# A change to a kernel

A Trainium2 kernel in Tile. Each change is traced through the code before it is run; then its result is given, and at the end why.

## The inputs

From the reference program:

~~~python
D_MODEL = 1024
BATCH = 1
SEQ = 256
DEPTH = 2
GRID_W = 64
CTX_LEN = 256
EPS = 1e-6
NEG_INF = -1e30
POOL_GROUPS = 4
POOL_GROUP_DIM = 128
POOL_DIM = POOL_GROUPS * POOL_GROUP_DIM
POOL_WINDOWS = (2, 4, 8, 16)
HEAD_DIM = 64
N_HEADS = 8
N_KV_HEADS = 2
GQA_GROUP = N_HEADS // N_KV_HEADS
Q_DIM = N_HEADS * HEAD_DIM
KV_DIM = N_KV_HEADS * HEAD_DIM
AB_IN_DIM = POOL_DIM + Q_DIM + 2 * KV_DIM
AB_OUT_DIM = POOL_DIM + Q_DIM
WINDOW = 128
BLOCK = 128
ROPE_THETA = 10000.0
GDN_HEADS = 8
GDN_HEAD_DIM = 128
GDN_DIM = GDN_HEADS * GDN_HEAD_DIM
CONV_K = 5
CHUNK = 64
GDN_IN_DIM = 4 * GDN_DIM + 4 * GDN_HEADS
D_FF = 2816
N_EXPERTS = 8
TOP_K = 2
D_EXPERT = 3584
kernel_name = 'hybrid_pool_swa_gdn_moe_dit'
_drawn_inputs = setup_inputs
def setup_inputs(seed: int = 0) -> dict:
    key = jax.random.key(seed)
    ks = jax.random.split(key, 40)
    f32 = jnp.float32
    D = D_MODEL
    def nrm(i, shape, scale):
        return jax.random.normal(ks[i], shape, f32) * scale
    def gain(i, n):
        return 1.0 + 0.05 * jax.random.normal(ks[i], (n,), f32)
    dt = jnp.exp(jax.random.uniform(ks[27], (2, GDN_HEADS), f32, minval=math.log(1e-3), maxval=math.log(1e-1)))
    dt_bias = dt + jnp.log(-jnp.expm1(-dt))
    return {
        'x': nrm(0, (BATCH, SEQ, D), 1.0),
        'c': nrm(1, (BATCH, D), 1.0),
        'ctx': nrm(2, (BATCH, CTX_LEN, D), 1.0),
        'c_ctx': nrm(3, (D,), 1.0),
        'l0_mod_w': nrm(4, (D, 6 * D), 0.5 * D ** -0.5),
        'l0_mod_b': nrm(5, (6 * D,), 0.02),
        'l0_mix_pre': gain(6, D),
        'l0_mix_post': gain(7, D),
        'l0_ffn_pre': gain(8, D),
        'l0_ffn_post': gain(9, D),
        'l0_w_in': nrm(10, (D, AB_IN_DIM), D ** -0.5),
        'l0_pool_w': nrm(11, (POOL_GROUPS, POOL_GROUP_DIM, POOL_GROUP_DIM), POOL_GROUP_DIM ** -0.5),
        'l0_pool_scale': gain(12, POOL_DIM),
        'l0_sinks': nrm(13, (N_HEADS,), 0.5),
        'l0_w_out': nrm(14, (AB_OUT_DIM, D), AB_OUT_DIM ** -0.5),
        'l0_ffn_w1': nrm(15, (D, D_FF), D ** -0.5),
        'l0_ffn_w3': nrm(16, (D, D_FF), D ** -0.5),
        'l0_ffn_w2': nrm(17, (D_FF, D), D_FF ** -0.5),
        'l1_mod_w': nrm(18, (D, 6 * D), 0.5 * D ** -0.5),
        'l1_mod_b': nrm(19, (6 * D,), 0.02),
        'l1_mix_pre': gain(20, D),
        'l1_mix_post': gain(21, D),
        'l1_ffn_pre': gain(22, D),
        'l1_ffn_post': gain(23, D),
        'l1_w_in': nrm(24, (D, GDN_IN_DIM), D ** -0.5),
        'l1_conv_w': nrm(25, (CONV_K, 3 * GDN_DIM), CONV_K ** -0.5),
        'l1_a_log': jnp.log(jax.random.uniform(ks[26], (2, GDN_HEADS), f32, minval=1.0, maxval=16.0)),
        'l1_dt_bias': dt_bias,
        'l1_out_norm': gain(28, GDN_HEAD_DIM),
        'l1_w_out': nrm(29, (GDN_DIM, D), GDN_DIM ** -0.5),
        'l1_router': nrm(30, (D, N_EXPERTS), D ** -0.5),
        'l1_moe_w1': nrm(31, (N_EXPERTS, D, D_EXPERT), D ** -0.5),
        'l1_moe_w3': nrm(32, (N_EXPERTS, D, D_EXPERT), D ** -0.5),
        'l1_moe_w2': nrm(33, (N_EXPERTS, D_EXPERT, D), D_EXPERT ** -0.5),
    }
def setup_inputs(seed=0):
    import zlib
    import numpy as np
    out = dict(_drawn_inputs(seed))
    spreads = {}
    factors = {'l0_sinks': 8.0, 'l1_mix_post': 2.87, 'l1_ffn_post': 4.36, 'l1_out_norm': 2.668}
    for name, (base, spread) in spreads.items():
        noise = np.random.default_rng([zlib.crc32(name.encode()), seed]).standard_normal(out[name].shape)
        drawn = base * np.exp(spread * noise) if base else spread * noise
        out[name] = jnp.asarray(drawn.astype(out[name].dtype))
    for name, factor in factors.items():
        out[name] = (out[name] * factor).astype(out[name].dtype)
    return out
~~~

## The kernel

This version passes the check below. Parts that the changes do not touch are left out, as marked.

~~~python
import math
from contextlib import ExitStack
import numpy as np
import concourse.bass as bass
import concourse.tile as tile
from concourse import mybir
from concourse._compat import with_exitstack
F32 = mybir.dt.float32
F32R = mybir.dt.float32r
I32 = mybir.dt.int32
BF16 = mybir.dt.bfloat16
AF = mybir.ActivationFunctionType
OP = mybir.AluOpType
AX = mybir.AxisListType
P = 128
D = 1024
KD = D // P
SEQ = 256
# ... lines 19 to 22 left out
NE = 8
FE = 3584
NCH = FE // 512
HD = 128
NH = 8
BIG = 1e30
CAP = 128
SMALL = 64
NSM = 4
NLEAD = 3
NW = 28
NU = 10
# ... lines 35 to 46 left out
_CONST_COLS = {}
def _constants():
# ... lines 49 to 65 left out
    cols, at = [], 0
# ... lines 67 to 72 left out
def _mixer_constants():
# ... lines 74 to 76 left out
    pos = [(t // 64).astype(np.float32), (t % 64).astype(np.float32)]
# ... lines 78 to 99 left out
def _layout(i):
# ... lines 101 to 127 left out
    for h0 in range(0, NH, 2):
        for c in (1, 2, 0, 3):
            for h in (h0, h0 + 1):
                at = c * NH * HD + h * HD
# ... lines 132 to 147 left out
class Ctx:
    pass
@with_exitstack
def trunk(ctx, tc, I, out, dbg=None, stop=None):
    nc = tc.nc
    dbg = dbg or {}
    V, S, G, TE = nc.vector, nc.scalar, nc.gpsimd, nc.tensor
# ... lines 155 to 157 left out
    wp = ctx.enter_context(tc.tile_pool(name="wp", bufs=3))
# ... lines 159 to 161 left out
    def psA():
        return pa.tile([P, 512], F32, tag="A", name="psA")
    def psB():
        return pb.tile([P, 512], F32, tag="B", name="psB")
    def f(ap):
        return ap.bitcast(F32)
# ... lines 168 to 174 left out
    def C(name):
        at, n = _CONST_COLS[name]
        return cst[:, at:at + n]
    ident = C("ident")
# ... lines 179 to 199 left out
    def load(src, pool=None):
# ... lines 201 to 203 left out
    def split_w(src, n=1024):
        both_ = wp.tile([P, 2, n], F32R, tag="w", name="w")
        hi, lo = both_[:, 0], both_[:, 1]
        S.activation(hi, src, AF.Copy)
        V.tensor_sub(lo, src, f(hi))
        return hi, lo
    def mm3w(ps, ah, al, bh, bl, start, stop):
        TE.matmul(ps, ah, bh, start=start, stop=False)
        TE.matmul(ps, al, bh, start=False, stop=False)
        TE.matmul(ps, ah, bl, start=False, stop=stop)
    def mm3(ps, ah, al, bh, bl, start, stop):
        TE.matmul(ps, ah, bh, start=start, stop=False)
        TE.matmul(ps, ah, bl, start=False, stop=False)
        TE.matmul(ps, al, bh, start=False, stop=stop)
# ... lines 218 to 226 left out
        S.activation(r, ss, AF.Ln, bias=eps, scale=scale)
        S.activation(r, r, AF.Exp, scale=-0.5)
# ... lines 229 to 242 left out
    def to_hT(xns, r, ab, ps_of, name):
        A, B = ab
        both_ = hp.tile([P, KD, 2, SEQ], F32R, tag="hx", name=name + "x")
# ... lines 246 to 265 left out
    def post_begin(ps, grow, ss, w2, junk_of=None):
        junk = (junk_of or w2)()
        S.activation(junk, ps, AF.Square, accum_out=ss)
# ... lines 269 to 286 left out
    hp = ctx.enter_context(tc.tile_pool(name="hp", bufs=2))
# ... lines 288 to 292 left out
    S.activation(ce, cT, AF.Exp, scale=-1.0)
    V.tensor_scalar(ce, ce, 1.0, None, op0=OP.add)
# ... lines 295 to 302 left out
    def hT_tiles(n=T):
        hi, lo = [], []
        for i in range(2):
            both_ = hp.tile([P, 2, KD // 2, n], F32R, tag="hx", name="hh")
# ... lines 307 to 331 left out
    gq = gqs.enter_context(tc.tile_pool(name="gq", bufs=2))
# ... lines 333 to 339 left out
    for t in range(4):
        src = I["x"] if t < 2 else I["ctx"]
# ... lines 342 to 353 left out
    def mod_begin(l, j, load=load, raws=None):
        vec = j // 2
        raws = raws or mod_load(l, j, load)
        ps = psB()
# ... lines 358 to 369 left out
    def mod_end(begun_):
        l, j, pt = begun_
        vec, half = j // 2, j % 2
        if vec in (2, 5):
            post = w2()
            src = I[l + "_post"][vec // 3:vec // 3 + 1, half * 512:(half + 1) * 512]
# ... lines 376 to 383 left out
        else:
# ... lines 385 to 391 left out
            if vec in (1, 4):
# ... lines 393 to 395 left out
                ks = slice(half * 4, (half + 1) * 4)
# ... lines 397 to 416 left out
    with ExitStack() as mx:
# ... lines 418 to 577 left out
        def read(qt):
# ... lines 579 to 582 left out
            for kt in range(nt):
# ... lines 584 to 595 left out
                at = (k0 // P + kt) * P
# ... lines 597 to 669 left out
    def ffn(half, acc_of, up_of, load, fill=lambda s: None):
        hi, hilo = hid["f", half][0], wide["f", half]
        acc = {}
        def up(s):
            g_ = w2()
            for b in range(2):
                raw = load(I["ffn13"][2 * s + b])
                hs = w2()
                for i in range(2):
                    ps2 = up_of()
                    wh, wl = split_w(raw[:, i * 1024:(i + 1) * 1024])
                    for k in range(KD):
                        c = slice(k * P, (k + 1) * P)
                        if k < KD - 1:
                            TE.matmul(ps2, wh[:, c], hilo[:, k], start=k == 0, stop=False)
                        TE.matmul(ps2[:, 0:SEQ], wl[:, c], hi[:, k], start=False, stop=False)
                        if k == KD - 1:
                            TE.matmul(ps2, wh[:, c], hilo[:, k], start=False, stop=True)
                    h_ = hs[:, i * SEQ:(i + 1) * SEQ]
                    S.activation(h_, ps2[:, SEQ:], AF.Copy)
                    V.tensor_add(h_, h_, ps2[:, 0:SEQ])
                ps = hs
                gs = g_[:, b * SEQ:(b + 1) * SEQ]
                sg = w2()[:, :SEQ]
                if half:
                    S.activation(sg, ps[:, :SEQ], AF.Silu)
                else:
                    S.activation(sg, ps[:, :SEQ], AF.Tanh, scale=0.5)
                    V.scalar_tensor_tensor(sg, sg, 1.0, ps[:, :SEQ], op0=OP.add, op1=OP.mult)
                V.tensor_mul(gs, sg, ps[:, SEQ:])
                yield True
            gh = gq.tile([P, 512], F32R, tag="gh", name="gh")
            gl = gq.tile([P, 512], F32R, tag="gl", name="gl")
            if half:
                S.activation(gh, g_, AF.Copy)
                V.tensor_sub(gl, g_, f(gh))
            else:
                S.activation(gh, g_, AF.Copy, scale=0.5)
                V.scalar_tensor_tensor(gl, g_, 0.5, f(gh), op0=OP.mult, op1=OP.subtract)
            parts.append((gh, gl))
        def down(s):
            raw = load(I["ffn2"][s])
            gh, gl = parts.pop(0)
            if not acc:
                for t in range(2):
                    for n in range(2):
                        acc[t, n] = acc_of()
            for q in range(2):
                fb = 2 * s + q
                wh, wl = split_w(raw[:, q * 1024:(q + 1) * 1024])
                for t in range(2):
                    for n in range(2):
                        tt = slice(q * SEQ + t * P, q * SEQ + (t + 1) * P)
                        c = slice(n * 512, (n + 1) * 512)
                        mm3w(acc[t, n], gh[:, tt], gl[:, tt], wh[:, c], wl[:, c], fb == 0, fb == FFB - 1)
            yield True
# ... lines 726 to 746 left out
    for _ in to_hT([xnf[2], xnf[3]], 1, AB["l0", 1], psB, "f"):
# ... lines 748 to 772 left out
        for g_ in gens:
            yield from g_
    flow((ffn(1, psA, psB, slab0, fill), 1))
    down = ffn(0, psB, psA, load)
    flow((stream_hT(1, psA), 1), (down, R0), lead=True)
    l0.close()
    l1 = ExitStack()
    lp = l1.enter_context(tc.tile_pool(name="lp", bufs=1, reuse_waits="tile", side="right"))
    up = l1.enter_context(tc.tile_pool(name="up", bufs=NU, reuse_waits="tile", side="right"))
    xp = l1.enter_context(tc.tile_pool(name="xp", bufs=NP, reuse_waits="tile", side="right"))
# ... lines 783 to 786 left out
    def u2():
        return up.tile([P, 512], F32, tag="u2", name="u2")
# ... lines 789 to 799 left out
    V.tensor_scalar(onorm, onorm, 0.5, None, op0=OP.mult)
# ... lines 801 to 813 left out
    def col(i):
        return slice(i * P, (i + 1) * P)
    def decays(half):
        jh, jl = hid["j", half]
        ps = psA()
# ... lines 819 to 824 left out
        ps = psA()
# ... lines 826 to 838 left out
        S.activation(sgn, sgn, AF.Exp, scale=-1.0)
        S.activation(sgn, sgn, AF.Ln, bias=1.0)
# ... lines 841 to 847 left out
        ps = psA()
# ... lines 849 to 867 left out
    def blocks(p_, c, half, ps_of):
        jh, jl = hid["j", half]
        raw = load(I["w_qkvz"][p_, c])
        ps = ps_of()
        for h in range(2):
            wh, wl = split_w(raw[:, h * 1024:(h + 1) * 1024])
# ... lines 874 to 878 left out
        for ps in blocks(p_, c, half, ps_of):
# ... lines 880 to 892 left out
        S.activation(th, o, AF.Tanh, scale=0.5)
        V.scalar_tensor_tensor(o, th, 1.0, o, op0=OP.add, op1=OP.mult)
        ps = ps_of()
# ... lines 896 to 906 left out
    def turned(src, ps_of, dst):
        ps = ps_of()
# ... lines 909 to 912 left out
    def staggered(gens, lag):
        active, at = [], 0
# ... lines 915 to 971 left out
        ps = psA()
# ... lines 973 to 978 left out
    def scores(u):
        g = decay[u.half]
        h0 = 2 * u.p
        u.P, u.QK = [], []
        for t in range(2):
# ... lines 984 to 992 left out
            def masked(dst, op):
                for d in range(2):
                    sg = 1 - 2 * d
# ... lines 996 to 1006 left out
            kk = psA()
# ... lines 1008 to 1011 left out
    def read_scores(u):
        for t in range(2):
            kk = psA()
# ... lines 1015 to 1019 left out
    def eliminate(us):
# ... lines 1021 to 1032 left out
        Y = w2()
# ... lines 1034 to 1052 left out
    def inverse(u, t):
        Pt = u.P[t].rearrange("p (s i) -> p s i", s=4)
        Ye = u2()
        for d in range(2):
            src = u.Y[t][d]
            src = (src[:, :, ::-1] if d == 0 else src)[:, :, None, :].to_broadcast([P, 2, 8, 16])
# ... lines 1059 to 1063 left out
        ps = psA()
# ... lines 1065 to 1069 left out
        ps = mm_heads(lambda i: Po[:, col(i)], lambda i: X[:, col(i)])
# ... lines 1071 to 1079 left out
        ps = psA()
# ... lines 1081 to 1088 left out
        ps = psA()
# ... lines 1090 to 1096 left out
        ps = psA()
# ... lines 1098 to 1105 left out
    def scan(u):
# ... lines 1107 to 1113 left out
        for step in range(2):
# ... lines 1115 to 1128 left out
            last = lat and step == 1
# ... lines 1130 to 1136 left out
            if lat:
# ... lines 1138 to 1142 left out
                for d in range(2):
                    ot = u.o[:, 256 * tt[d]:256 * tt[d] + 256]
                    src = ps5[:, 256 * d:256 * d + 256]
# ... lines 1146 to 1149 left out
                    for h in range(2):
                        V.scalar_tensor_tensor(ot[:, col(h)], ps4[:, col(2 * d + h)], g.eg[:, d, tt[d], h0 + h:h0 + h + 1],
                                               ot[:, col(h)], op0=OP.mult, op1=OP.add)
            if not last:
                if step == 0:
                    ps = psA()
                    for i in range(4):
                        TE.transpose(ps[:, col(i)], u.kT[:, col(i)], ident)
                    kr = u2()
                    S.activation(kr, ps, AF.Copy)
                ps3 = mm_heads(lambda i: kr[:, ht(*tile_(i))], lambda i: vs[:, col(i)])
                sn = w2()
                if st is None:
                    S.activation(sn, ps3, AF.Copy)
                else:
                    for i in range(4):
                        h, t = tile_(i)
                        V.scalar_tensor_tensor(sn[:, col(i)], st[:, col(i)], g.cd[:, i // 2, t, h0 + h:h0 + h + 1],
                                               ps3[:, col(i)], op0=OP.mult, op1=OP.add)
# ... lines 1169 to 1172 left out
    def gated(u):
# ... lines 1174 to 1179 left out
        if not yhl:
            both_ = hp.tile([P, 2, KD, SEQ], F32R, tag="hx", name="yh")
            yhl.extend(both_[:, i] for i in range(2))
        yh, yl = yhl
        yield True
        on = u2()
        ps = psA()
        for t in range(2):
            for h in range(2):
                i = 2 * t + h
                S.activation(on[:, col(i)], u.o[:, col(i)], AF.Copy, scale=ss[:, i:i + 1])
                TE.transpose(ps[:, ht(h, t)], on[:, col(i)], ident)
        y = u2()
        V.scalar_tensor_tensor(y, ps, onorm, u.gate, op0=OP.mult, op1=OP.mult)
# ... lines 1194 to 1197 left out
    def front(us, cond):
        yield from until(cond)
        for u in us:
            yield from until(lambda: u.kT is not None)
            yield from scores(u)
        yield from eliminate(us)
        for u in us:
            u.step = 1
    def back(us):
        a, b = us
        yield from until(lambda: a.step and b.step)
        def inv(u):
            u.T = {}
            u.step = 2
            yield from both(inverse(u, 0), inverse(u, 1))
            u.step = 3
        def rest(u):
            yield from until(lambda: u.vr is not None)
            if u.half == 0:
                yield from until(lambda: u.qT is not None)
                yield from read_scores(u)
            yield from scan(u)
            u.step = 4
            if u.half == 0:
                yield from until(lambda: u.gate is not None)
                yield from gated(u)
            u.step = 5
        yield from inv(a)
        yield from both(inv(b), rest(a))
        yield from rest(b)
    def quad(i, half):
        us = []
        for p_ in (2 * i, 2 * i + 1):
            u = Ctx()
            u.p, u.half = p_, half
            u.kT = u.vr = u.qT = u.gate = None
            u.step = 0
            u.home = dict(k=w2, P=w2, QK=w2)
            us.append(u)
# ... lines 1237 to 1243 left out
    def pipe(gens):
        yield from staggered(gens, LAG)
        ended.append(True)
# ... lines 1247 to 1250 left out
    for u in r0:
        u.may_start = u.may_go = lambda: 0 in decay
        u.may_end = lambda: r0[0].step >= W0
    for u in q0:
        u.home = dict(k=w2, P=x2, QK=w2)
    r1[0].home = dict(k=g2("gh"), P=g2("gl"), QK=x2)
    r1[1].home = dict(k=g2("gh"), P=x2, QK=x2 if NP > 5 else w2)
    for u in r1:
        u.may_start = lambda: q1[1].step >= W1
        u.may_go = lambda: r0[0].step >= W2
        u.may_end = lambda: r1[0].step >= W3
    parts = [project(us, us[0].half, psB if us[0].half == 0 else psA) for us in (q0, q1, r0, r1)]
    todo = []
    for part in ORDER.split():
        at = 2 * "kvqg".index(part[0])
        todo += parts[int(part[1])][at:at + 2]
    acc = {}
    A1, B1 = AB["l1", 1]
    def turned_logits(ps, src, first, last):
        tr = psA()
        for j in range(4):
            TE.transpose(tr[:, col(j)], src[:, col(j)], ident)
# ... lines 1273 to 1275 left out
        for j in range(4):
            TE.matmul(ps[:, 0:NE], T_[:, col(j)], rgain[:, (0 if first else 4) + j, :], start=first and j == 0,
                      stop=last and j == 3)
    def old_logits():
        V.tensor_mul(rgain, router, A1[:, :, 0:1].to_broadcast([P, KD, NE]))
        ps = psA()
        for k in range(KD):
            TE.matmul(ps[:, 0:NE], B1[:, k, 0:1].to_broadcast([P, P]), router[:, k, :], start=k == 0, stop=k == KD - 1)
        V.tensor_copy(rshift, ps[:, 0:NE])
        yield True
        for t in range(2):
            ps = psB()
            for n in range(2):
                for _ in turned_logits(ps, xt[t][:, n * 512:(n + 1) * 512], n == 0, n == 1):
                    pass
                yield True
            V.tensor_copy(lgold[:, t], ps[:, 0:NE])
    def output():
        yield from gates()
        yield from old_logits()
        yield from until(lambda: ended)
        for t in range(2):
            for n in range(2):
                acc[t, n] = psB()
        for s in range(4):
            yield from until(lambda: (r0 + r1)[s].step >= 5)
            raw = load(I["w_out1"][s])
            w = [split_w(raw[:, q * 1024:(q + 1) * 1024]) for q in range(2)]
            def product(t, n, q):
                k = 2 * s + q
                c = slice(n * 512, (n + 1) * 512)
                mm3w(acc[t, n], yhl[0][:, k, col(t)], yhl[1][:, k, col(t)], w[q][0][:, c], w[q][1][:, c],
# ... lines 1308 to 1320 left out
    flow((after(front(q0, lambda: True), back(q0), back(q1), back(r0), back(r1)), lambda: (RC, RC2)[0 in decay]),
         (after(decays(1), front(q1, lambda: q0[0].step >= F0), front(r0, lambda: q1[0].step >= F1),
                front(r1, lambda: r0[0].step >= F2)), lambda: (RF, RF2)[0 in decay]),
         (pipe(todo), lambda: (RP, RP2)[0 in decay]),
         (after(down, stream_hT(0, psB), decays(0)), RD),
         (after(until(lambda: 0 in decay and r0[0].step >= M0), output()), RO))
    l1.close()
    gqs.close()
    if stop == "l1":
        wk.close()
        return
    rw2 = ctx.enter_context(tc.tile_pool(name="rw2", bufs=NR, reuse_waits="tile", side="right"))
    turn = [0]
    spare = {}
    def slab(src):
        turn[0] += 1
        if turn[0] in spare:
            t = spare[turn[0]]()
            nc.sync.dma_start(t, src)
            return t
        return load(src, rw2)
    def split_slab(src):
        hi = rawp.tile([P, 2048], F32R, tag="raw", name="whi")
        lo = wp.tile([P, 2048], F32R, tag="w", name="wlo")
        S.activation(hi, src, AF.Copy)
        V.tensor_sub(lo, src, f(hi))
        return hi, lo
    raw2 = hp.tile([P, 2, 2048], F32, tag="hx", name="raw")
    for j, tag in enumerate(("hh", "hl")):
        spare[1 + j] = lambda j=j: raw2[:, j]
        spare[NR + 3 + j] = lambda tag=tag: mo.tile([P, 2048], F32, tag=tag, name="raw")
    region = ExitStack()
    region.enter_context(tc.manual_schedule(engines={mybir.EngineType.DVE, mybir.EngineType.Activation,
                                                     mybir.EngineType.PE}))
    raws0 = [slab(I[n][0, 0, 0]) for n in ("moe1", "moe3")]
    ready = [split_w(raws0[0][:, 0:1024])]
    grow = rows["l1", 2, 0]
    y = [Ctx(), Ctx()]
    def gained(t, n):
        S.activation(y[t].junk[n], acc[t, n], AF.Square, accum_out=y[t].ss[:, n:n + 1])
# ... lines 1361 to 1367 left out
        V.scalar_tensor_tensor(xs, y[t].tmp[n], y[t].r2, xs, op0=OP.mult, op1=OP.add)
# ... lines 1369 to 1371 left out
    for t in range(2):
# ... lines 1373 to 1376 left out
        y[t].lg = psB()
        y[t].turned = [turned_logits(y[t].lg, y[t].tmp[n], n == 0, n == 1) for n in range(2)]
# ... lines 1379 to 1382 left out
    for n in range(2):
        next(a.turned[n])
    next(a.turned[0], None)
# ... lines 1386 to 1390 left out
    ready.append(split_w(raws0[1][:, 0:1024]))
    next(b.turned[0])
    next(a.turned[1], None)
    next(b.turned[1])
    squares(0)
    for n in range(2):
        next(b.turned[n], None)
# ... lines 1398 to 1401 left out
    wk.close()
    mo = ctx.enter_context(tc.tile_pool(name="mo", bufs=1, reuse_waits="tile"))
    tm = ctx.enter_context(tc.tile_pool(name="tm", bufs=4, reuse_waits="tile"))
    def m2():
        return tm.tile([P, 512], F32, tag="m2", name="m2")
    lg = mo.tile([P, 2, NE], F32, name="lg")
    yacc = []
    xnh = mo.tile([P, 2, D], F32R, name="xnh")
    xnl = mo.tile([P, 2, D], F32R, name="xnl")
    def normed(t):
        for n in range(2):
            s = slice(n * 512, (n + 1) * 512)
            xn = m2()
            V.tensor_scalar(xn, xt[t][:, s], y[t].r3, None, op0=OP.mult)
            S.activation(xnh[:, t, s], xn, AF.Copy)
            y[t].xn = getattr(y[t], "xn", []) + [xn]
    def lows(t, n):
        s = slice(n * 512, (n + 1) * 512)
# ... lines 1420 to 1425 left out
    rank = mo.tile([P, 2, NE], F32, name="rank")
    picked = mo.tile([P, 2, NE], BF16, name="picked")
    def ranks(t):
        hf = mo.tile([P, SEQ], F32, tag="hf", name="hf", bufs=2)
        more, same = (hf[:, i * NE * NE:(i + 1) * NE * NE].rearrange("p (e j) -> p e j", e=NE) for i in range(2))
        other = lg[:, t, None, :].to_broadcast([P, NE, NE])
        mine = lg[:, t, :, None].to_broadcast([P, NE, NE])
        V.tensor_tensor(same, other, mine, op=OP.is_equal)
        V.tensor_tensor(more, other, mine, op=OP.is_gt)
# ... lines 1435 to 1448 left out
    ps = psB()
# ... lines 1450 to 1454 left out
    pos = mo.tile([P, 2, NE], F32, name="pos")
    V.scalar_tensor_tensor(pos, picked, -4096.0, ps[:, 0:2 * NE].rearrange("p (t e) -> p t e", t=2),
                           op0=OP.mult, op1=OP.add)
    most = mo.tile([P, 1], F32, name="most")
    dump("pos", pos)
    iota = C("iota")
    comb = mo.tile([P, 2, NE], F32, name="comb")
    most_i = mo.tile([P, 1], I32, name="most_i")
    totals = ps
    def gains():
        ohs = []
        for r in range(2):
            oh_ = mo.tile([P, 2, NE], F32, name=f"oh{r}")
            V.tensor_scalar(oh_, rank, float(r), None, op0=OP.is_equal)
            ohs.append(oh_)
        v0 = mo.tile([P, 2], F32, name="v0")
        V.tensor_reduce(v0, lg, axis=AX.X, op=OP.max)
        V.tensor_mul(lg, lg, ohs[1])
        e2 = mo.tile([P, 2], F32, name="e2")
        V.tensor_reduce(e2, lg, axis=AX.X, op=OP.add)
        V.tensor_sub(e2, e2, v0)
        S.activation(e2, e2, AF.Exp)
        g1 = mo.tile([P, 2], F32, name="g1")
        V.tensor_scalar(g1, e2, 1.0, None, op0=OP.add)
        V.reciprocal(g1, g1)
        V.tensor_mul(e2, e2, g1)
        V.tensor_mul(comb, ohs[0], g1[:, :, None].to_broadcast([P, 2, NE]))
        V.tensor_mul(ohs[1], ohs[1], e2[:, :, None].to_broadcast([P, 2, NE]))
        V.tensor_add(comb, comb, ohs[1])
        dump("comb", comb)
    nq = NE - 1
    perm = mo.tile([P, nq, nq], F32, name="perm")
    over = mo.tile([P, NE], F32, name="over")
    index = mo.tile([P, nq], I32, name="index")
    pos_s = mo.tile([P, 2, nq], F32, name="pos_s")
    comb_s = mo.tile([P, 2, nq], F32, name="comb_s")
    fold = mo.tile([P, SMALL], F32, name="fold")
    def square(tile_):
        return tile_[:, :nq * nq].rearrange("p (a b) -> p a b", a=nq)
    def sort():
        key = mo.tile([P, SEQ], F32, tag="hf", name="hf", bufs=2)
        tmp = mo.tile([P, SEQ], F32, tag="hf", name="hf", bufs=2)
        numbers = iota[:, 1:NE]
        keys, ranks_ = key[:, 0:nq], key[:, NE:NE + nq]
        V.scalar_tensor_tensor(keys, totals[:, 2 * NE + 1:3 * NE], float(NE), numbers, op0=OP.mult, op1=OP.add)
        V.tensor_tensor(square(tmp), keys[:, None, :].to_broadcast([P, nq, nq]),
                        keys[:, :, None].to_broadcast([P, nq, nq]), op=OP.is_lt)
        V.tensor_reduce(ranks_, square(tmp), axis=AX.X, op=OP.add)
        V.tensor_tensor(perm, ranks_[:, None, :].to_broadcast([P, nq, nq]),
                        iota[:, 0:nq, None].to_broadcast([P, nq, nq]), op=OP.is_equal)
        V.tensor_mul(square(tmp), perm, numbers[:, None, :].to_broadcast([P, nq, nq]))
        V.tensor_reduce(key[:, 2 * NE:2 * NE + nq], square(tmp), axis=AX.X, op=OP.add)
        V.tensor_copy(index, key[:, 2 * NE:2 * NE + nq])
        for src, dst in ((pos, pos_s), (comb, comb_s)):
            for t in range(2):
                V.tensor_mul(square(tmp), perm, src[:, t, None, 1:NE].to_broadcast([P, nq, nq]))
                V.tensor_reduce(dst[:, t], square(tmp), axis=AX.X, op=OP.add)
        V.tensor_scalar(over[:, 0:1], eps, 0.0, None, op0=OP.mult)
        V.tensor_scalar(over[:, 1:NE], ranks_, float(NSM), float(CAP - SMALL), op0=OP.is_lt, op1=OP.mult)
        V.tensor_add(key[:, 4 * NE:5 * NE], over, totals[:, 2 * NE:3 * NE])
        V.tensor_reduce(most, key[:, 4 * NE:5 * NE], axis=AX.X, op=OP.max)
        V.tensor_copy(most_i, most)
        V.tensor_add(fold, ident[:, 0:SMALL], ident[:, SMALL:2 * SMALL])
    def gathered(k, rhs, n, dst):
        ps = psA()
        for xn in (xnh, xnl):
# ... lines 1521 to 1545 stand in the diff
    def route_small(x):
        oh = mo.tile([P, 2, NSM, 2, SMALL], F32R, name="ohs")
        for e in range(NSM):
            for t in range(2):
                V.tensor_scalar(oh[:, t, e], iota[:, None, 0:SMALL].to_broadcast([P, 2, SMALL]), -4096.0,
# ... lines 1551 to 1656 stand in the diff
            if not yacc:
                yacc_ = mo.tile([P, 2, D], F32, tag="hh", name="yacc")
                yacc.extend(yacc_[:, t] for t in range(2))
            for n in range(2):
                s = slice(n * 512, (n + 1) * 512)
                S.activation(yh_[:, s], y[n], AF.Copy)
                V.tensor_sub(yl_[:, s], y[n], f(yh_[:, s]))
            yield
            for t in range(2):
                for n in range(2):
                    s = slice(n * 512, (n + 1) * 512)
# ... lines 1668 to 1684 stand in the diff
    region.close()
    expert(lambda n, c, s: I[n][0, c, s], large[0], lambda t: comb[:, t, 0:1], True)
    small = []
    oTs = mo.tile([P, NSM, 2, P], F32R, name="oTs")
    xs_ = hp.tile([P, KD, NSM, P], F32R, tag="hx", name="xs")
    def sorted_experts():
        for at in range(nq):
            number = nc.values_load(index[0:1, at:at + 1], engines=[mybir.EngineType.SP], min_val=1, max_val=NE - 1)
            def w(n, c, s, number=number):
                return I[n][bass.ds(number, 1), c, s].rearrange("o p f -> (o p) f")
            if at < NSM:
                into = Ctx()
                into.small = True
                into.x = lambda k, at=at: xs_[:, k, at, :]
                into.oT = lambda t, at=at: oTs[:, at, t]
                small.append(into)
            else:
                into = large[at - NSM + 1]
            expert(w, into, lambda t, at=at: comb_s[:, t, at:at + 1])
    def units():
        for c in range(NLEAD):
            yield large[0], c
        ls = [(i, c) for i in range(NE - NSM) for c in range(NCH)][NLEAD:]
        for i in range(NSM):
            for c in range(NCH):
                yield small[i], c
# ... lines 1711 to 1761 stand in the diff
            one = mo.tile([P, 2, 2], F32, name="one")
            for t in range(2):
                V.scalar_tensor_tensor(one[:, t, 0:1], pos[:, t, bass.ds(e, 1)], -float(CAP), over[:, bass.ds(e, 1)],
                                       op0=OP.add, op1=OP.add)
            V.tensor_copy(one[:, :, 1:2], comb[:, :, bass.ds(e, 1)])
            into = Ctx()
            into.small = False
            x_ = hp.tile([P, 2, KD, 2, P], F32R, tag="hx", name="xl")
            into.x = x_[:, 0]
            for _ in route_large(into, lambda t: one[:, t, 0:1]):
                pass
# ... lines 1773 to 1782 stand in the diff
    halves = [(t, n, slice(n * 512, (n + 1) * 512)) for t in range(2) for n in range(2)]
    tmps = [post_begin(yacc[t][:, s], rows["l1", 5, 0][n], sss[t][:, n:n + 1], m2, psA) for t, n, s in halves]
    rs = [rstd_of_two(ss) for ss in sss]
    for (t, n, s), tmp in zip(halves, tmps):
        V.scalar_tensor_tensor(xt[t][:, s], tmp, rs[t], xt[t][:, s], op0=OP.mult, op1=OP.add)
        nc.sync.dma_start(out[0, t * P:(t + 1) * P, s], xt[t][:, s])
def kernel(**inputs):
    import concourse.bacc as _bacc
    from concourse.bass_utils import run_bass_kernel_spmd as _run
    nc = _bacc.Bacc("TRN2", target_bir_lowering=False, num_devices=1)
    arrays = _layout(inputs)
    arrays["consts"] = _CONSTS
    arrays["mixc"] = _MIXC
    aps = {n: nc.dram_tensor("in_" + n, a.shape, mybir.dt.from_np(a.dtype), kind="ExternalInput").ap()
           for n, a in arrays.items()}
    out = nc.dram_tensor("out", (1, SEQ, D), F32, kind="ExternalOutput").ap()
    with tile.TileContext(nc) as tc:
        trunk(tc, aps, out)
    r = _run(nc, [{"in_" + n: a for n, a in arrays.items()}], core_ids=[0])
    return r.results[0]["out"]
~~~

## The check

Each version is built for the chip and then run in the instruction-level simulator with its race detector on. The run must end, and the outputs must be finite and agree with the reference within bounds. A version can fail by a data race, a semaphore race, a deadlock, NaN or inf, wrong values, a read of memory that it has not written, or a refusal by the build. The simulator fills memory that was never written with NaN and refuses most reads of bytes that still belong to an earlier tile. Tile gives a tile its slot at its first write; tiles of one tag take their slots in the order in which the code first writes them, while other ready work may be reordered; a deadlock over slots is found when the kernel is built. The race detector takes semaphore waits and drains, with what follows from them, as order. Queue order serves between TensorE's matmuls and transposes, except in the row-tile case below; on another engine it does not order a compute instruction's write after an earlier compute instruction's read, whatever the distance. It also counts as data races, when nothing orders them, two engines on one PSUM bank and 32-partition quadrant, reads included; two matmuls from different row tiles of one tiling mode into one bank and quadrant; and two Pool instructions in which different Q7 cores both read or both write the same 16 partitions, the cores being counted from each operand's start partition. A wait on an engine's compute instruction covers its earlier compute instructions. Most reads of SBUF or PSUM bytes last written under another tensor's name are refused, padding included.

## Change 1, to the kernel above

~~~diff
--- before.py
+++ after.py
@@ -1521,25 +1521,29 @@
             for t in range(2):
                 TE.matmul(ps[:, :SEQ], xn[:, t, k * P:(k + 1) * P], rhs[t], start=xn is xnh and t == 0,
                           stop=xn is xnl and t == 1)
+        yield
         hf = mo.tile([P, SEQ], F32, tag="hf", name="hf", bufs=2)
         S.activation(hf[:, :n], ps[:, :n], AF.Identity, bias=B1[:, k, 0:1], scale=A1[:, k, 0:1])
         hi, lo = dst
         src = hf[:, :n] if n == P else hf[:, :n].rearrange("p (e s) -> p e s", e=NSM)
         S.activation(hi, src, AF.Copy)
         V.tensor_sub(lo, src, f(hi))
-    def route_large(into, place):
+    def route_large(into, place, at_once=False):
         oh = mo.tile([P, 2, P], F32R, tag="oh", name="oh")
         for t in range(2):
             V.tensor_scalar(oh[:, t], iota, -4096.0, place(t), op0=OP.add, op1=OP.is_equal)
         yield
         for k in range(KD):
-            gathered(k, [oh[:, t, None, :].to_broadcast([P, 2, P]) for t in range(2)], P,
-                     (into.x[:, k, 0, :], into.x[:, k, 1, :]))
-            if k % 2:
+            for _ in gathered(k, [oh[:, t, None, :].to_broadcast([P, 2, P]) for t in range(2)], P,
+                              (into.x[:, k, 0, :], into.x[:, k, 1, :])):
+                if not at_once:
+                    yield
+            if at_once and k % 2:
                 yield
         ps = psA()
         for t in range(2):
             TE.transpose(ps[:, col(t)], f(oh[:, t]), ident)
+        yield
         oT = mo.tile([P, 2, P], F32R, tag="oT", name="oT", bufs=2)
         S.activation(oT.rearrange("p t s -> p (t s)"), ps[:, :SEQ], AF.Copy)
         into.oT = lambda t: oT[:, t]
@@ -1551,106 +1555,89 @@
                                 pos_s[:, t, e:e + 1], op0=OP.add, op1=OP.is_equal)
         yield
         for k in range(KD):
-            gathered(k, [oh[:, t, :, 0, :] for t in range(2)], SEQ, (x[:, k, :, 0:SMALL], x[:, k, :, SMALL:]))
-            if k % 2:
-                yield
+            yield from gathered(k, [oh[:, t, :, 0, :] for t in range(2)], SEQ,
+                                (x[:, k, :, 0:SMALL], x[:, k, :, SMALL:]))
         for h in range(2):
             ps = psA()
             for i in range(4):
                 TE.transpose(ps[:, col(i)], f(oh[:, i % 2, 2 * h + i // 2].rearrange("p a s -> p (a s)")), ident)
+            yield
             S.activation(oTs[:, 2 * h:2 * h + 2].rearrange("p e t s -> p (e t s)"), ps, AF.Copy)
-    pending = []
-    def later(*work):
-        for g_ in pending[:]:
-            g_()
-        pending[:] = work
     def expert(w, into, gain, first=False):
         y = []
         small_ = into.small
-        def up(c, ahead=None, raws=None, between=None):
-            h1, h3 = psA(), psA()
-            def high(ps, wh, k, s):
-                if small_:
-                    TE.matmul(ps, into.x(k), wh[:, s], start=k == 0, stop=False)
-                else:
-                    TE.matmul(ps, into.x[:, k, 0, :], wh[:, s], start=k == 0, stop=False)
-                    TE.matmul(ps, into.x[:, k, 1, :], wh[:, s], start=False, stop=False)
-            def low(ps, wl, k, s):
-                TE.matmul(ps, into.x(k) if small_ else into.x[:, k, 0, :], wl[:, s], start=False, stop=k == KD - 1)
-            for kh in range(2):
-                if kh and between:
-                    between()
-                if raws and not kh:
-                    for q in range(2):
-                        next(ahead, None)
-                        for raw_, ps in zip(raws, (h1, h3)):
-                            wh, wl = ready.pop(0) if ready else split_w(raw_[:, q * 1024:(q + 1) * 1024])
-                            for kk in range(2):
-                                s = slice(kk * 512, (kk + 1) * 512)
-                                high(ps, wh, 2 * q + kk, s)
-                                low(ps, wl, 2 * q + kk, s)
-                    next(ahead, None)
-                    next(ahead, None)
-                    continue
-                for name, ps in (("moe1", h1), ("moe3", h3)):
-                    wh, wl = split_slab(slab(w(name, c, kh)))
-                    ks = [(4 * kh + i, slice(i * 512, (i + 1) * 512)) for i in range(4)]
+        def ups(u):
+            u.h = []
+            def part(name, kh, i):
+                ks = [(4 * kh + b, slice(b * 512, (b + 1) * 512)) for b in range(4)]
+                def high(wh, ks=ks):
+                    if not u.h:
+                        u.h.extend([psA(), psA()])
                     for k, s in ks:
-                        high(ps, wh, k, s)
-                    def lows_(ps=ps, wl=wl, ks=ks):
-                        for k, s in ks:
-                            low(ps, wl, k, s)
-                    later(lows_)
-            def hidden():
-                if small_:
-                    into.sg = [m2(), m2()]
-                    S.activation(into.sg[0], h1, AF.Copy)
-                    S.activation(into.sg[1], h3, AF.Copy)
-                else:
-                    into.sg = m2()
-                    S.activation(into.sg, h1, AF.Silu)
-                    V.tensor_mul(into.sg, into.sg, h3)
-            pending.append(hidden)
-        def turn_(sg, final=False):
-            ps = psA()
-            gh = (tm if final else mo).tile([P, 512], F32R, tag="m2" if final else "gh", name="gh")
+                        if small_:
+                            TE.matmul(u.h[i], into.x(k), wh[:, s], start=k == 0, stop=False)
+                        else:
+                            TE.matmul(u.h[i], into.x[:, k, 0, :], wh[:, s], start=k == 0, stop=False)
+                            TE.matmul(u.h[i], into.x[:, k, 1, :], wh[:, s], start=False, stop=False)
+                def low(wl, ks=ks):
+                    for k, s in ks:
+                        TE.matmul(u.h[i], into.x(k) if small_ else into.x[:, k, 0, :], wl[:, s], start=False,
+                                  stop=k == KD - 1)
+                return (name, u.c, kh), high, low, ks
+            return [part(name, kh, i) for kh in range(2) for i, name in enumerate(("moe1", "moe3"))]
+        def hidden1(u):
+            u.sg = m2()
+            S.activation(u.sg, u.h[0], AF.Copy if small_ else AF.Silu)
+        def hidden3(u):
             if small_:
-                for i in range(2):
+                u.sg3 = m2()
+                S.activation(u.sg3, u.h[1], AF.Copy)
+            else:
+                V.tensor_mul(u.sg, u.sg, u.h[1])
+        def turned_(u):
+            u.ps = psA()
+            if small_:
+                for i, src in enumerate((u.sg, u.sg3)):
                     for b in range(4):
                         at = (4 * i + b) * SMALL
-                        TE.matmul(ps[:, at:at + SMALL], sg[i][:, col(b)], fold, start=True, stop=True)
-                g = m2()
-                S.activation(g[:, 0:256], ps[:, 0:256], AF.Silu)
-                V.tensor_mul(g[:, 256:], g[:, 0:256], ps[:, 256:])
-                g4 = g[:, 256:].rearrange("p (b s) -> p b s", b=4)
-                gv = gh.rearrange("p (b i s) -> p b i s", b=4, i=2)
+                        TE.matmul(u.ps[:, at:at + SMALL], src[:, col(b)], fold, start=True, stop=True)
+            else:
+                for b in range(4):
+                    TE.transpose(u.ps[:, col(b)], u.sg[:, col(b)], ident)
+        def gates1(u):
+            if small_:
+                u.g = m2()
+                S.activation(u.g[:, 0:256], u.ps[:, 0:256], AF.Silu)
+                V.tensor_mul(u.g[:, 256:], u.g[:, 0:256], u.ps[:, 256:])
+            else:
+                u.gh = mo.tile([P, 512], F32R, tag="gh", name="gh")
+                u.gl = mo.tile([P, 512], F32R, tag="gl", name="gl")
+                S.activation(u.gh, u.ps, AF.Copy)
+                V.tensor_sub(u.gl, u.ps, f(u.gh))
+        def gates2(u):
+            if small_:
+                own = getattr(u, "last", False)
+                u.gh = (tm if own else mo).tile([P, 512], F32R, tag="m2" if own else "gh", name="gh")
+                g4 = u.g[:, 256:].rearrange("p (b s) -> p b s", b=4)
+                gv = u.gh.rearrange("p (b i s) -> p b i s", b=4, i=2)
                 S.activation(gv[:, :, 0, :], g4, AF.Copy)
                 V.tensor_sub(gv[:, :, 1, :], g4, f(gv[:, :, 0, :]))
-                return gh, None
-            for b in range(4):
-                TE.transpose(ps[:, col(b)], sg[:, col(b)], ident)
-            gl = mo.tile([P, 512], F32R, tag="gl", name="gl")
-            S.activation(gh, ps, AF.Copy)
-            V.tensor_sub(gl, ps, f(gh))
-            return gh, gl
-        def down(c, ghl, between=None):
-            gh, gl = ghl
-            if not y:
-                y.extend([psB(), psB()])
-            for fh_ in range(2):
-                if fh_ and between:
-                    between()
-                wh, wl = split_slab(slab(w("moe2", c, fh_)))
+        def downs(u):
+            def part(fh_):
                 parts_ = [(2 * fh_ + q, n, slice(q * 1024 + n * 512, q * 1024 + (n + 1) * 512))
                           for q in range(2) for n in range(2)]
-                for b, n, s in parts_:
-                    TE.matmul(y[n], gh[:, col(b)], wh[:, s], start=c == 0 and b == 0, stop=False)
-                    if not small_:
-                        TE.matmul(y[n], gl[:, col(b)], wh[:, s], start=False, stop=False)
-                def lows_(wl=wl, parts_=parts_):
+                def high(wh):
+                    if not y:
+                        y.extend([psB(), psB()])
                     for b, n, s in parts_:
-                        TE.matmul(y[n], gh[:, col(b)], wl[:, s], start=False, stop=c == NCH - 1 and b == 3)
-                later(lows_)
+                        TE.matmul(y[n], u.gh[:, col(b)], wh[:, s], start=u.c == 0 and b == 0, stop=False)
+                        if not small_:
+                            TE.matmul(y[n], u.gl[:, col(b)], wh[:, s], start=False, stop=False)
+                def low(wl):
+                    for b, n, s in parts_:
+                        TE.matmul(y[n], u.gh[:, col(b)], wl[:, s], start=False, stop=u.c == NCH - 1 and b == 3)
+                return ("moe2", u.c, fh_), high, low, None
+            return [part(fh_) for fh_ in range(2)]
         def finish():
             yhl_ = mo.tile([P, 2, D], F32R, tag="hl", name="yhl_")
             yh_, yl_ = yhl_[:, 0], yhl_[:, 1]
@@ -1668,17 +1655,19 @@
                     ps = psA()
                     TE.matmul(ps, into.oT(t), yh_[:, s], start=True, stop=False)
                     TE.matmul(ps, into.oT(t), yl_[:, s], start=False, stop=True)
+                    yield
                     if first:
                         V.tensor_scalar(yacc[t][:, s], ps, gain(t), None, op0=OP.mult)
                     else:
                         V.scalar_tensor_tensor(yacc[t][:, s], ps, gain(t), yacc[t][:, s], op0=OP.mult, op1=OP.add)
-        into.up, into.turn, into.down, into.finish = up, turn_, down, finish
+        into.w, into.ups, into.downs, into.finish = w, ups, downs, finish
+        into.hidden1, into.hidden3, into.turned, into.gates1, into.gates2 = hidden1, hidden3, turned_, gates1, gates2
         return into
     xl_ = hp.tile([P, 2, KD, 2, P], F32R, tag="hx", name="xl")
     large = [Ctx() for _ in range(NE - NSM)]
     for i, into in enumerate(large):
         into.small, into.x = False, xl_[:, i % 2]
-    ahead = route_large(large[0], lambda t: pos[:, t, 0:1])
+    ahead = route_large(large[0], lambda t: pos[:, t, 0:1], True)
     next(ahead)
     for t, n in ((1, 0), (0, 1), (1, 1)):
         lows(t, n)
@@ -1711,51 +1700,103 @@
                 if ls:
                     j, c_ = ls.pop(0)
                     yield large[j], c_
-    last = None
-    ending, aheads = [], []
-    count = NE * NCH
-    def begin_end(into):
-        ending.append(into.finish())
-        next(ending[0])
-    for n, (into, c) in enumerate(units()):
-        if n == 0:
-            into.up(c, ahead, raws0)
-            later()
-            for _ in ahead:
-                pass
-            gains()
-            sort()
-            aheads = [route_small(xs_)]
-            next(aheads[0])
-        else:
-            got = []
-            into.up(c, between=lambda: got.append(last.turn(last.sg)))
-            if n == count - 1:
-                last.down(last.c, got.pop(), lambda: got.append(into.turn(into.sg, True)))
+    def delayed(gen):
+        yield
+        yield from gen
+    def fetch(into, part):
+        return split_slab(slab(into.w(*part[0])))
+    u = Ctx()
+    u.into, u.c = large[0], 0
+    parts_ = large[0].ups(u)
+    for q in range(2):
+        next(ahead, None)
+        for i in range(2):
+            wh, wl = ready.pop(0) if ready else split_w(raws0[i][:, q * 1024:(q + 1) * 1024])
+            for kk in range(2):
+                both_ = [(2 * q + kk, slice(kk * 512, (kk + 1) * 512))]
+                parts_[i][1](wh, both_)
+                parts_[i][2](wl, both_)
+    for _ in ahead:
+        pass
+    for part in parts_[2:]:
+        wh, wl = fetch(large[0], part)
+        part[1](wh)
+        part[2](wl)
+    gains()
+    sort()
+    large[0].hidden1(u)
+    large[0].hidden3(u)
+    sorted_experts()
+    chunks = [u]
+    for into, c in list(units())[1:]:
+        u = Ctx()
+        u.into, u.c = into, c
+        chunks.append(u)
+    region = ExitStack()
+    region.enter_context(tc.manual_schedule(engines={mybir.EngineType.DVE, mybir.EngineType.Activation,
+                                                     mybir.EngineType.PE}))
+    steps = []
+    count = len(chunks)
+    def step(u, part, *then):
+        steps.append((u.into, part, list(then)))
+    for n in range(1, count + 1):
+        before = chunks[n - 1]
+        b_ = before.into
+        if n < count:
+            u = chunks[n]
+            for at, part in enumerate(u.into.ups(u)):
+                step(u, part, *{0: [("pe", b_.turned, before)], 1: [("post", b_.gates1, before)],
+                                2: [("post", b_.gates2, before)], 3: []}[at])
+        for at, part in enumerate(b_.downs(before)):
+            if n < count:
+                step(before, part, ("post", (u.into.hidden1, u.into.hidden3)[at], u))
             else:
-                last.down(last.c, got[0])
-            if ending:
-                next(ending.pop(), None)
-            if last.c == NCH - 1:
-                pending.append(lambda last=last: begin_end(last))
-        if n == 1:
-            sorted_experts()
-        if into in large and c == 0 and into is not large[-1]:
-            i = large.index(into) + 1
-            aheads.append(route_large(large[i], lambda t, i=i: pos_s[:, t, NSM + i - 1:NSM + i]))
-        for _ in range(3 if n < 3 else 1):
-            if n and aheads:
+                step(before, part)
+            if n == count - 1 and at == 1:
+                last = chunks[-1]
+                last.last = True
+                steps[-1][2].append(("post", lambda u_: [g_(u_) for g_ in (u_.into.turned, u_.into.gates1, u_.into.gates2)],
+                                     last))
+        if before.c == NCH - 1:
+            steps[-1][2].append(("end", before.into.finish, None))
+    aheads = [route_small(xs_)] + [route_large(large[i], lambda t, i=i: pos_s[:, t, NSM + i - 1:NSM + i])
+                                   for i in range(1, len(large))]
+    free = {1: 0}
+    for i in range(2, len(large)):
+        free[i] = max(at for at, (into, part, _) in enumerate(steps) if into is large[i - 2] and part[3])
+    ending = []
+    split = [fetch(*steps[at][:2]) for at in range(2)]
+    low_ = None
+    for at, (into, part, then) in enumerate(steps):
+        wh, wl = split.pop(0)
+        part[1](wh)
+        if low_:
+            low_()
+        low_ = lambda part=part, wl=wl: part[2](wl)
+        for what, g_, u in then:
+            if what == "pe":
+                g_(u)
+        if at + 2 < len(steps):
+            split.append(fetch(*steps[at + 2][:2]))
+        for what, g_, u in then:
+            if what == "post":
+                g_(u)
+        if ending:
+            if next(ending[0], 0) == 0:
+                ending.pop(0)
+        if aheads:
+            i = len(large) - len(aheads)
+            if i == 0 or at > free[i] + 2:
                 if next(aheads[0], 0) == 0:
                     aheads.pop(0)
-        last = into
-        last.c = c
-    last.down(last.c, got[0])
-    later()
+        for what, g_, u in then:
+            if what == "end":
+                ending.append(delayed(g_()))
+    low_()
     while ending:
-        for _ in ending.pop():
+        for _ in ending.pop(0):
             pass
-    for _ in last.finish():
-        pass
+    region.close()
     n_most = nc.values_load(most_i[0:1, 0:1], min_val=0, max_val=SEQ + CAP - SMALL)
     with tc.If(n_most > CAP):
         with tc.For_i(0, NE) as e:
@@ -1773,10 +1814,18 @@
             expert(lambda n, c, s: I[n][bass.ds(e, 1), c, s].rearrange("o p f -> (o p) f"), into,
                    lambda t: one[:, t, 1:2])
             for c in range(NCH):
-                into.up(c)
-                later()
-                into.down(c, into.turn(into.sg))
-                later()
+                u = Ctx()
+                u.into, u.c = into, c
+                for part in into.ups(u):
+                    wh, wl = fetch(into, part)
+                    part[1](wh)
+                    part[2](wl)
+                for g_ in (into.hidden1, into.hidden3, into.turned, into.gates1, into.gates2):
+                    g_(u)
+                for part in into.downs(u):
+                    wh, wl = fetch(into, part)
+                    part[1](wh)
+                    part[2](wl)
             for _ in into.finish():
                 pass
     sss = [sp.tile([P, 2], F32, tag="ss2", name="ss2") for t in range(2)]
~~~

### Trace

1. The diff in order.
 - `gathered` becomes a generator that yields between its matmuls and its PSUM read (psA, `hf`).
 - `route_large` gains `at_once` and a yield after the transposes (psA, `oh`, `oT`). `route_small` does the same for its `ohs`, `oTs`, `xs_`.
 - `expert` loses `up/turn_/down/later`. It gains `ups`, `hidden1/3`, `turned_`, `gates1/2`, `downs` (psA `h`, `ps`; psB `y`; tags m2, gh, gl).
 - `finish` yields between each product and its read.
 - The driver becomes a list of steps inside a second `manual_schedule` over DVE, Activation and PE, fetching two slabs ahead (tags raw, w).
 - The overflow loop is rewritten with the new pieces.

2. Unit order. Chunks 0-2 are large0 c0-2. After that a small chunk and, while `ls` holds something, a large chunk alternate. `ls` has 28-3=25 entries against 28 small units, so large3 c6 is chunk 52 and chunks 53-55 are small3 c4-c6; count is 56. Iteration n covers steps 6(n-1) to 6(n-1)+5: four `ups` of chunk n (ups0..ups3), then two `downs` of chunk n-1.

3. First chunk. `next(ahead)` makes `oh`. With `at_once` the next call yields after k=0,1, before `high` uses k=2q+kk = 0,1; q=1 has k=2,3. `for _ in ahead` completes k=4..7 before `parts_[2:]`. `start` falls on k==0 and `stop` on k==7 in each bank. `gains()` and `sort()` write `comb`, `index`, `pos_s`, `comb_s` and `fold` before `sorted_experts()` and the region. Closed.

4. Are lows finished before h is read? The low of ups2 (moe1, kh=1) issues at ups3, and the low of ups3 issues at downs0 before post. `hidden1` reads h[0] in downs0's post and `hidden3` reads h[1] in downs1's post. Both follow the last accumulating matmul, and Tile's dependencies add the wait.

5. gh and gl, one buffer each. The low of downs1 issues at the next ups0. `gates1` (large) writes gh/gl at ups1 and `gates2` (small) writes gh at ups2, both after that low. The exception is the last chunk: its gates run in downs1's post while the low using the previous gh is still held back to the next step. One shared slot would make a cycle there. `own` puts that gh under m2, and chunk 55 is small by step 2, so gh and gl are not touched. m2 then holds sg, sg3, g and gh: four, and tm has `bufs=4`. Closed.

6. Tag w, `bufs=3`. At step s the low of s-1 has issued before the fetch of s+2. The live lows are s, s+1 and s+2: exactly three. A hi tile is released by high(s), ahead of the same fetch, so two raw slots suffice even though the bufs of `rawp` are left out.

7. psA count. The bufs lines of pa and pb are left out. `output` holds four psB at once, and PSUM has eight banks (the Trainium skill's PSUM page), so pa can have at most four. Can five be live? A gather in flight keeps one and a finish keeps one. At ups1 h[0], the turned ps and h[1] add three. Then h[1] would block PE until a slot came free, the low of s-1 behind it would block DVE's `lo` of s+2, and `gates1` behind that could not free ps.

8. Phases for that. Large0's last ups is chunk 10, so `free[2]`=57. Its downs are steps 64 and 65, and the end is appended at 65. Step 66 is the bare yield of `delayed`, and 67 (ups1) copies y without psA. Steps 68-71 issue the four products, and 72 (ups0) reads the last. At ups1 the finish therefore holds none: gather, h[0], ps and h[1] make four. At ups0 gather, finish, h[0] and ps make four. From ups2 to downs0 h[0], h[1], finish and gather make four. Each end is appended at a downs1, and ends lie several chunks apart (10, 15, 24, 29...), so no second finish shifts the phase. Closed at exactly four.

9. oT, `bufs=2`. `route_large` for large2 starts at step 60, gathers at 61-68, transposes at 69 and writes oT at 70. Large0's oT is read by the finish until the t=1, n=1 product of step 71. Activation thus stands at step 70 waiting for a PE instruction of step 71. Does PE need anything behind that wait? The high of 71 uses weights fetched at 69. The low of 70 uses weights fetched at 68. The product needs `yh_` from 67 and a psA slot. `hidden1` freed h[0] in 70's post, before the oT write, and DVE read product t0n1 at 70 after only the hi of 72, which also precedes the oT write. Live are h[1], product t1n0 and the transposes: three, so a fourth slot is free. PE runs the product, oT is released and Activation resumes. `route_large` for large3 has the same phase at `free[3]`=141. No cycle.

10. Routed inputs. `route_small` takes steps 0-11, and `xs_` is complete at step 9; small0's first high is step 12. large1 routes at steps 12-22 and is first used at step 66. large2 overwrites `xl_[:, 0]` from step 62, after large0's last low at 58. `raw2`, the old occupant of an hx slot, is released after `raws0` is split, before `xs_` first needs it.

11. psB and y. At most one large and one small y pair is live, four banks. Large0's y is read at step 67; large1's first down comes in iteration 13. `totals` is read by `sort` before any y is written.

12. Bank use and legality. `gates1` reads one ps from Activation then DVE, but gl depends on gh and g's second half on the first; Tile also orders same-bank pairs. Small `turned_` issues eight start/stop matmuls on disjoint columns, so the clearing of written-bits by `start` harms nothing already finished. Outputs to gh/gl and reads of `fold` keep their dtypes. No Pool instruction is added.

13. Tail and overflow loop. `low_()` issues before the last finish is drained. In the loop each part runs high then low, gates follow `hidden3`, `gates2` does nothing for a large expert, and `finish` is run to its end. `getattr(u, "last", False)` is set only on chunk 55. Closed.

14. Weighing. No data path or written range is lost. The riskiest new access is the oT write of step 70, which waits on a product one step later; the psA slot freed by `hidden1` and by the t0n1 read closes it. What remains is an unprinted pool size. A pass is forecast.

Verdict before the run: it passes the check (chance of passing: 80 in 100).

### Result

The version passed the check. It also gave the right result on a Trainium2 chip.

## Why change 1 passed

A near version deadlocked:

~~~text
DeadlockException: Deadlock detected!
Tile gh_17181 (needed by I-17182, InstActivation from kernel.py::1622) is waiting for a slot of tag 'gh' (without tag= or offset=, a tile's tag is its name) of pool 'mo' (bufs=1); all of that tag's slots are held by gh_17120.
If the tiles on a line above must be live at the same time, raise bufs= for their tag or give some of them another tag.
  line 1846, in kernel: with tile.TileContext(nc) as tc:
~~~

From that version to this one:

~~~diff
--- before.py
+++ after.py
@@ -1617,5 +1617,6 @@
         def gates2(u):
             if small_:
-                u.gh = mo.tile([P, 512], F32R, tag="gh", name="gh")
+                own = getattr(u, "last", False)
+                u.gh = (tm if own else mo).tile([P, 512], F32R, tag="m2" if own else "gh", name="gh")
                 g4 = u.g[:, 256:].rearrange("p (b s) -> p b s", b=4)
                 gv = u.gh.rearrange("p (b i s) -> p b i s", b=4, i=2)
@@ -1754,4 +1755,5 @@
             if n == count - 1 and at == 1:
                 last = chunks[-1]
+                last.last = True
                 steps[-1][2].append(("post", lambda u_: [g_(u_) for g_ in (u_.into.turned, u_.into.gates1, u_.into.gates2)],
                                      last))
~~~

The easiest place to break is the end of the pipeline. In the usual order, `gates2` writes the one-slot tag "gh" at the third `ups` step. By then the held-back low of the previous chunk's second `downs` part, which reads the old gh, has already issued.

Chunk 55 (small3 c6) has no such gap. Its `turned`, `gates1` and `gates2` run in the post of chunk 54's second `downs` step. PE then has `part[1](wh)` of chunk 55 first, which needs the new gh, and `low_()` of chunk 54 behind it, which still reads the old one.

With both tiles in tag "gh", Activation waits for the slot, PE waits for Activation, and the releasing matmuls stand behind PE's wait. `manual_schedule` keeps that order. The near version's message shows tag 'gh' of pool 'mo' (bufs=1), all held by gh_17120, and a waiting InstActivation. Line 1622 is the first write of gh in the small branch of `gates2`, and the only gh that the repair moves is that of chunk 55, so the waiting tile is chunk 55's and the holder is chunk 54's.

`own = getattr(u, "last", False)` and `last.last = True` move the last gh to tag "m2". There sg, sg3, g and gh make four, which is `bufs=4` of `tm`. The deciding rule, one slot and a fixed order, comes from the code and the message.

The trace in hindsight. The forecast was right. Step 5 decided it: it named the last chunk as the exception, saw that "One shared slot would make a cycle there", and counted four m2 tiles. The near version's message confirms that cycle. The recount agrees: 56 chunks, `free[2]` = 57, `free[3]` = 141, products at steps 68 to 71, oT at step 70. Steps 6, 7, 8, 9 and 11 rested on left-out pool sizes for `rawp`, `pa` and `pb`. The pass settles that those pools suffice and that the oT wait of step 9 closes. The overflow loop of step 13 was judged by reading, and the result does not say whether it was entered.

To carry over. When a hand-ordered pipeline holds a consumer back by one step, check the shortened last iteration: the next tile of a one-slot tag may be written before the held-back readers of the old tile issue. Also count the tag to which such a tile is moved.
